# A change to a kernel

A Trainium2 kernel in raw Bass. Each change is traced through the code before it is run; then its result is given, and at the end why.

## The inputs

From the reference program:

~~~python
D_MODEL = 1024
BATCH = 1
SEQ = 1024
DEPTH = 1
DEC_BATCH = 8
DEC_SEQ = 4
PAST_LEN = 1024
PAGE_SIZE = 128
HEAD_DIM = 64
A_HEADS = 8
A_KV_HEADS = 2
A_GROUP = A_HEADS // A_KV_HEADS
IDX_HEADS = 8
IDX_DIM = 64
TOPK_MAX = 256
B_HEADS = 4
N_GROUPS = 3
DILATED_GROUPS = ((128, 1), (512, 4), (2048, 16))
MEM_TOKENS = 256
MEM_HEADS = 4
D_FF = ((8 * D_MODEL // 3 + 255) // 256) * 256
ROPE_THETA = 10000.0
RMS_EPS = 1e-6
BLOCK_Q = 128
A_Q = A_HEADS * HEAD_DIM
A_KV = A_KV_HEADS * HEAD_DIM
IDX_Q = IDX_HEADS * IDX_DIM
B_W = B_HEADS * HEAD_DIM
MEM_W = MEM_HEADS * HEAD_DIM
IN_SPLITS = (A_Q, A_KV, A_KV, IDX_Q, IDX_DIM, IDX_HEADS) + (B_W,) * (3 * N_GROUPS) + (D_MODEL, D_MODEL)
D_IN = sum(IN_SPLITS)
SPLIT_OFFSETS = tuple(int(c) for c in np.cumsum(IN_SPLITS)[:-1])
ATTN_SCALE = HEAD_DIM ** -0.5
IDX_SCALE = (IDX_HEADS * IDX_DIM) ** -0.5
kernel_name = "hybrid_dsa_dilated_gated_decoder_step"
~~~

The reference program's inputs, by name, type and shape:

~~~text
x_prompt: float32 [1, 1024, 1024]
x_sample: float32 [8, 4, 1024]
mem_prompt: float32 [1, 256, 1024]
cache_attn_kv: float32 [1, 80, 128, 2, 2, 64]
cache_idx_k: float32 [1, 80, 128, 64]
cache_win1_kv: float32 [1, 8, 128, 2, 4, 64]
cache_win2_kv: float32 [1, 8, 512, 2, 4, 64]
cache_win3_kv: float32 [1, 8, 1024, 2, 4, 64]
cache_mem_kv: float32 [1, 8, 256, 2, 4, 64]
page_table: int32 [8, 8]
g_mix: float32 [1, 1024]
w_in: float32 [1, 1024, 5704]
w_br_a: float32 [1, 512, 1024]
w_br_b: float32 [1, 256, 1024]
w_out: float32 [1, 1024, 1024]
g_mem: float32 [1, 1024]
w_mem_q: float32 [1, 1024, 256]
w_mem_kv: float32 [1, 1024, 512]
w_mem_o: float32 [1, 256, 1024]
g_ffn: float32 [1, 1024]
w_ffn_in: float32 [1, 1024, 5632]
w_ffn_out: float32 [1, 2816, 1024]
g_final: float32 [1024]
~~~

## The kernel

This version passes the check below. Parts that the changes do not touch are left out, as marked.

~~~python
import numpy as np
import concourse.bass as bass
from concourse import mybir
from contextlib import ExitStack
F32 = mybir.dt.float32
F32R = mybir.dt.float32r
I32 = mybir.dt.int32
ALU = mybir.AluOpType
ACT = mybir.ActivationFunctionType
AX = mybir.AxisListType.X
P = 128
D = 1024
KC = D // P
SEQ = 1024
NT = SEQ // P
DB, DS = 8, 4
NS = DB * DS
T = SEQ + NS
TILES = NT + 1
TP = TILES * P
THIRD = T // 3
PAST, PAGE = 1024, 128
NPG = PAST // PAGE
HD = 64
AH, AKV = 8, 2
IH = 8
BH = 4
# ... lines 28 to 83 left out
def constants():
    c = {}
    c["ident"] = np.eye(P, dtype=np.float32)
    half = HD // 2
# ... lines 88 to 128 left out
def project_and_select(nc, d, sel, spare):
    ctx = ExitStack()
    with ctx:
# ... lines 132 to 140 left out
        ident = sb("ident1", [P, P])
# ... lines 142 to 169 left out
        probs = flat_rope[:, 512:1024]
# ... lines 171 to 173 left out
        logit_t = flat_qi[:, 2048:2048 + 3 * P].rearrange("p (g c) -> p g c", c=P)
# ... lines 175 to 206 left out
        s_row = sem("s_row")
# ... lines 208 to 218 left out
        s_max = sem("s_max")
# ... lines 220 to 311 left out
        with nc.Block() as block:
# ... lines 313 to 413 left out
            def _(act):
                def split_hi(n, j):
                    f = 2 * n + j
                    w = COLS[n][2]
                    act.wait_ge(s_raw[f % RAW], 16 * (f // RAW + 1))
                    if n >= 2:
                        act.wait_ge(s_z, FIRST_STEP[n - 1])
                    act.activation(w_hi[:, n % 2, 4 * j:4 * j + 4, 0:w], w_raw[:, f % RAW, :, 0:w], ACT.Copy).then_inc(s_whi, 1)
# ... lines 422 to 593 left out
            def _(pool):
                def split_lo(n, j):
                    f = 2 * n + j
                    w = COLS[n][2]
                    pool.wait_ge(s_whi, f + 1)
                    pool.tensor_tensor(w_lo[:, n % 2, 4 * j:4 * j + 4, 0:w], w_raw[:, f % RAW, :, 0:w],
                                       w_hi[:, n % 2, 4 * j:4 * j + 4, 0:w].bitcast(F32), ALU.subtract).then_inc(s_wlo, 1)
# ... lines 601 to 792 left out
            def _(pe):
# ... lines 794 to 850 left out
                def dot_pair(p):
# ... lines 852 to 856 left out
                    for c in range(0, n, 512):
                        w = min(512, n - c)
                        for e in range(2):
                            lo = e * HD
# ... lines 861 to 986 left out
def attend_window(nc, d, m_in, w_raw):
    ctx = ExitStack()
    with ctx:
        sb, ps, sem = alloc(nc, ctx)
        ident = sb("ident2", [P, P])
# ... lines 992 to 995 left out
        probs = sb("probs", [P, 3, 1024])
        probs_t = sb("probs_t", [P, 2, 1024])
        p_s = ps("p_s", [P, 2, 1024])
        p_t = ps("p_t", [P, 2, 512])
        p_o = ps("p_o", [P, 512])
        p_x = ps("p_x", [P, 512])
# ... lines 1002 to 1008 left out
        s_exp = sem("w_exp")
# ... lines 1010 to 1025 left out
        with nc.Block() as block:
# ... lines 1027 to 1110 left out
            def _(pe):
# ... lines 1112 to 1118 left out
                def logits(j):
# ... lines 1120 to 1124 left out
                    for h in range(BH):
                        lo = (h % 2) * HD
# ... lines 1127 to 1201 left out
def attend_sparse(nc, d, sel, oa, kv_pages):
    ctx = ExitStack()
    with ctx:
        sb, ps, sem = alloc(nc, ctx)
        ident = sb("ident_a", [P, P])
# ... lines 1207 to 1226 left out
        p_s = ps("pa_s", [P, 2, 512])
        p_o = ps("pa_o", [P, 2, 512])
        p_m = ps("pa_m", [P, 2, 512])
        p_t = ps("pa_t", [P, 2, 512])
# ... lines 1231 to 1237 left out
        s_row = [sem(f"a_row{u}") for u in range(2)]
        s_v = [sem(f"a_v{u}") for u in range(2)]
# ... lines 1240 to 1247 left out
        s_exp = sem("a_exp")
# ... lines 1249 to 1259 left out
        with nc.Block() as block:
            @block.sync
            def _(sp):
                def load_tile(i):
# ... lines 1264 to 1266 left out
                    queries = rows[:, 0:512].rearrange("p (h e) -> p h e", h=AH)
# ... lines 1268 to 1361 left out
            def _(dve):
                done = [0]
                def take(t):
# ... lines 1365 to 1385 left out
                    if kind == "q":
                        lo = q_st[HD:P, i % 3, 4 * c:4 * c + 4, :]
# ... lines 1388 to 1514 left out
def attend_sample_a(nc, d, sel, oa, ob, kv_pages, spare):
    ctx = ExitStack()
    with ctx:
        sb, ps, sem = alloc(nc, ctx)
        ident = sb("ident3", [P, P])
# ... lines 1520 to 1522 left out
        low = sb("low", [P, NT, 2, BH])
# ... lines 1524 to 1530 left out
        k_t = sb("k_t", [P, 2, PAST])
# ... lines 1532 to 1536 left out
        probs = sb("probs3", [P, 9 * P])
# ... lines 1538 to 1541 left out
        p_x = ps("p_x3", [P, 2, 512])
        p_s = ps("p_s3", [P, 2, 512])
        p_n = ps("p_n3", [P, 512])
        p_o = ps("p_o3", [P, 512])
        p_t = ps("p_t3", [P, 2, 512])
# ... lines 1547 to 1550 left out
        s_q = sem("b_q")
# ... lines 1552 to 1562 left out
        s_kt = sem("b_kt")
        s_ktev = sem("b_ktev")
        s_qk = sem("b_qk")
        s_sm = sem("b_sm")
        s_exp = sem("b_exp")
# ... lines 1568 to 1575 left out
        s_olo = sem("b_olo")
        s_obs = sem("b_obs")
        with nc.Block() as block:
# ... lines 1579 to 1603 left out
            def _(act):
# ... lines 1605 to 1610 left out
                for b in range(DB):
# ... lines 1612 to 1615 left out
                    if b % 4 == 3:
                        u = b // 4
                        act.wait_ge(s_sm, u + 1)
                        act.activation(probs[:, 0:NKS], probs[:, 0:NKS], ACT.Exp, scale=-1.0, bias=st[:, u, 0:1],
                                       accum_out=st[:, u, 1:2]).then_inc(s_exp, 1)
# ... lines 1621 to 1625 left out
                for i in range(NT):
                    act.wait_ge(s_ct, i + 1)
                    act.activation(ob[0][:, :, i * P:(i + 1) * P], p_t[:, i % 2, 0:256].rearrange("p (a c) -> p a c", a=2), ACT.Copy).then_inc(s_chi, 1)
                act.wait_ge(s_ot, 1)
                act.activation(oa[0][:, :, SEQ:T], p_n[:, 0:4 * NS].rearrange("p (a c) -> p a c", a=4), ACT.Copy).then_inc(s_ohi, 1)
            @block.gpsimd
            def _(pool):
                pool.memset(v_new[:, :], 0.0).then_inc(s_pad, 1)
                pool.memset(probs[:, NKS:9 * P], 0.0).then_inc(s_pad, 1)
            @block.vector
            def _(dve):
# ... lines 1637 to 1642 left out
                dve.wait_ge(s_q, 48)
# ... lines 1644 to 1664 left out
                def soft(u):
# ... lines 1666 to 1670 left out
                    dve.tensor_reduce(st[:, u, 0:1], probs[:, 0:NKS], AX, ALU.min).then_inc(s_sm, 1)
                def out(u):
                    dve.wait_ge(s_exp, u + 1)
# ... lines 1674 to 1692 left out
                for i in range(NT):
                    dve.wait_ge(s_chi, i + 1)
                    dve.tensor_tensor(ob[1][:, :, i * P:(i + 1) * P], p_t[:, i % 2, 0:256].rearrange("p (a c) -> p a c", a=2),
                                      ob[0][:, :, i * P:(i + 1) * P].bitcast(F32), ALU.subtract).then_inc(s_clo, 1)
# ... lines 1697 to 1702 left out
            def _(pe):
                pe.wait_ge(s_const, 48)
                pe.wait_ge(s_q, 48)
# ... lines 1706 to 1709 left out
                pe.transpose(p_x[:, 1, 0:NS], k_new[:, :], ident[0:NS, 0:NS]).then_inc(s_qt, 1)
                def kv_of(b):
                    return kv_pages[:, b, :, :] if b < PAGED else kv_late[:, b - PAGED, :, :]
                def turn_keys(b):
                    if b >= PAGED:
                        pe.wait_ge(s_kv[b - PAGED], 16 * NPG)
                    if b:
                        pe.wait_ge(s_ktev, b)
# ... lines 1718 to 1721 left out
                    t.then_inc(s_kt, 1)
                def values(u):
                    for c in range(3):
                        pe.wait_ge(s_exp, u + 1)
# ... lines 1726 to 1742 left out
                for b in range(DB):
# ... lines 1744 to 1753 left out
                    pe.wait_ge(s_ktev, b + 1)
# ... lines 1755 to 1778 left out
def mem_project(nc, d, km_t, vm, m_in, w_raw):
    ctx = ExitStack()
    with ctx:
        sb, ps, sem = alloc(nc, ctx)
        ident = sb("ident5", [P, P])
# ... lines 1784 to 1793 left out
        s_hi = sem("m_hi_s")
        s_lo = sem("m_lo_s")
# ... lines 1796 to 1799 left out
        s_kt = sem("m_kt")
        s_ktev = sem("m_ktev")
        s_out = sem("m_out")
        with nc.Block() as block:
# ... lines 1804 to 1812 left out
            def _(act):
# ... lines 1814 to 1818 left out
                a.then_inc(s_hi, 1)
# ... lines 1820 to 1823 left out
                act.wait_ge(s_kt, 1)
                act.activation(km_t[:, :, :].rearrange("p c k -> p (c k)"), p_k[:, :], ACT.Copy).then_inc(s_ktev, 1)
            @block.vector
            def _(dve):
                for u in range(2):
                    dve.wait_ge(s_whi, u + 1)
                    dve.tensor_tensor(w_lo[:, 4 * u:4 * u + 4, :], w_raw[:, 4 * u:4 * u + 4, :], w_hi[:, 4 * u:4 * u + 4, :].bitcast(F32), ALU.subtract).then_inc(s_wlo, 1)
                dve.wait_ge(s_hi, 1)
# ... lines 1832 to 1834 left out
                a.then_inc(s_lo, 1)
            @block.tensor
            def _(pe):
# ... lines 1838 to 1842 left out
                pe.wait_ge(s_lo, 1)
# ... lines 1844 to 1853 left out
                t.then_inc(s_kt, 1)
class InverseRoot:
    def __init__(self, name, sem, inv, p_sum, p_inv, ones, ident, st):
        self.inv, self.p_sum, self.p_inv, self.ones, self.ident, self.st = inv, p_sum, p_inv, ones, ident, st
        self.s_sum, self.s_mean, self.s_root, self.s_col, self.s_wide, self.s_inv = (sem(f"{name}_{x}") for x in ("sum", "mn", "root", "col", "wide", "inv"))
# ... lines 1859 to 1863 left out
    def tensor_wide(self, pe):
        pe.wait_ge(self.s_col, 1)
        for i in range(TILES):
            r = NS if i == NT else P
            if i == NT:
                pe.wait_ge(self.s_inv, 1)
# ... lines 1870 to 1884 left out
    def scalar_wide(self, act):
        for c in range(3):
            w = min(512, T - 512 * c)
            act.wait_ge(self.s_wide, c + 1)
            act.activation(self.inv[:, 512 * c:512 * c + w], self.p_inv[c % 2][:, 0:w], ACT.Copy).then_inc(self.s_inv, 1)
def merge(nc, d, oa, ob, h_t, n, inv, w_first, gains):
    ctx = ExitStack()
    with ctx:
        sb, ps, sem = alloc(nc, ctx)
        ident = sb("ident6", [P, P])
# ... lines 1895 to 1903 left out
        p_x = ps("p_x6", [P, 2, 512])
# ... lines 1905 to 1927 left out
        with nc.Block() as block:
            @block.sync
            def _(sp):
                sp.dma_start(ident[:, :], d["ident"]).then_inc(s_const, 16)
                def load_w(m):
# ... lines 1933 to 1935 left out
                    if m < KC:
                        cols = slice(m * P, (m + 1) * P)
                        sp.dma_start(w_raw[:, m % 2, 0:4, :], d["w_br_a"][0, :, cols].rearrange("(k p) c -> p k c", p=P)).then_inc(s_w[m % 2], 16)
                        sp.dma_start(w_raw[:, m % 2, 4:6, :], d["w_br_b"][0, :, cols].rearrange("(k p) c -> p k c", p=P)).then_inc(s_w[m % 2], 16)
                    else:
                        cols = slice((m - KC) * P, (m - KC + 1) * P)
# ... lines 1942 to 1955 left out
                for s in range(NBR):
# ... lines 1957 to 1959 left out
                    elif s % 2 and 2 <= (s + 1) // 2 < TILES:
# ... lines 1961 to 1973 left out
            def _(act):
                def split_hi(m):
                    act.wait_ge(s_w[m % 2], 32 * (m // 2 + 1))
                    if m >= 2:
                        act.wait_ge(s_y, 3 * (m - 1))
                    k = 6 if m < KC else KC
                    act.activation(w_hi[:, m % 2, 0:k, :], w_raw[:, m % 2, 0:k, :], ACT.Copy).then_inc(s_whi, 1)
                def take_x(i):
                    r = NS if i == NT else P
                    act.wait_ge(s_xt, i + 1)
                    act.activation(h_t[:, 0:4, i * P:i * P + r], p_x[:, 0, :].rearrange("p (k c) -> p k c", c=P)[:, :, 0:r], ACT.Copy).then_inc(s_xa, 1)
                split_hi(0)
                split_hi(1)
                for s, (m, t) in enumerate(steps):
# ... lines 1988 to 2002 left out
                    if t == 2 and m + 2 < 2 * KC:
                        split_hi(m + 2)
# ... lines 2005 to 2014 left out
            def _(dve):
                def split_lo(m):
                    dve.wait_ge(s_whi, m + 1)
                    k = 6 if m < KC else KC
                    dve.tensor_tensor(w_lo[:, m % 2, 0:k, :], w_raw[:, m % 2, 0:k, :], w_hi[:, m % 2, 0:k, :].bitcast(F32), ALU.subtract).then_inc(s_wlo, 1)
                def y_low(s):
                    m, t = steps[s]
                    dve.wait_ge(s_yhi, s + 1)
                    dve.tensor_tensor(n[1][:, m, t * THIRD:(t + 1) * THIRD], prod[:, s % 2, 0, :],
                                      n[0][:, m, t * THIRD:(t + 1) * THIRD].bitcast(F32), ALU.subtract).then_inc(s_ylo, 1)
                def take_x(i):
                    r = NS if i == NT else P
                    dve.wait_ge(s_xt, i + 1)
                    dve.tensor_copy(h_t[:, 4:8, i * P:i * P + r], p_x[:, 1, :].rearrange("p (k c) -> p k c", c=P)[:, :, 0:r]).then_inc(s_xd, 1)
                split_lo(0)
                split_lo(1)
                for s, (m, t) in enumerate(steps):
# ... lines 2032 to 2050 left out
                    if t == 2 and m + 2 < 2 * KC:
                        split_lo(m + 2)
            @block.tensor
            def _(pe):
                pe.wait_ge(s_const, 16)
                def turn_x(i):
# ... lines 2057 to 2061 left out
                    for k in range(KC):
                        x = pe.transpose(p_x[:, k // 4, k % 4 * P:k % 4 * P + r], x_in[i % 2][0:r, k * P:(k + 1) * P], ident[0:r, 0:r])
                    x.then_inc(s_xt, 1)
                for s, (m, t) in enumerate(steps):
# ... lines 2066 to 2075 left out
                    c = slice(t * THIRD, (t + 1) * THIRD)
# ... lines 2077 to 2085 left out
def attend_mem(nc, d, km_t, vm, h_t, n, inv_in, inv_out, w_first, gains):
    ctx = ExitStack()
    with ctx:
        sb, ps, sem = alloc(nc, ctx)
        ident = sb("ident7", [P, P])
# ... lines 2091 to 2094 left out
        qm_t = sb("qm_t", [P, 2, T])
        om = [sb(f"om_{x}", [P, 2, T], F32R) for x in ("hi", "lo")]
        probs = sb("probs7", [P, 2, D])
        probs_t = sb("probs_t7", [P, 2, D])
        om_row = sb("om_row", [P, 2, 256])
        top = sb("top7", [P, 2, BH])
        den = sb("den7", [P, 4, BH])
        rden = sb("rden7", [P, 2, BH])
        k_in = sb("k_in7", [P, 2, 2, 256])
        v_s = sb("v_s7", [P, DB, 2, 256])
        k_t = sb("k_t7", [P, 2, 512])
        q_bd = sb("q_bd7", [P, 2, P])
        logit_t = sb("logit_t7", [P, 2, P])
        probs_s = sb("probs_s7", [P, 256])
        probs_st = sb("probs_st7", [P, 2, P])
        st = sb("st7", [P, 4])
        acc = inv_out
        sq = probs_t[:, :, :].rearrange("p a b -> p (a b)")[:, 0:T].rearrange("p (a c) -> p a c", a=3)
        p_s = ps("p_s7", [P, 4, 512])
        p_t = ps("p_t7", [P, 2, 512])
        p_o = ps("p_o7", [P, 512])
        p_x = ps("p_x7", [P, 512])
# ... lines 2117 to 2120 left out
        s_q = sem("f_q")
        s_qev = sem("f_qev")
        s_pad = sem("f_pad")
        s_bd = sem("f_bd")
        s_k = [sem(f"f_k{u}") for u in range(2)]
        s_v = sem("f_v")
        s_kt = sem("f_kt")
        s_ktev = sem("f_ktev")
        s_g = sem("f_g")
        s_gev = sem("f_gev")
        s_r = sem("f_r")
        s_smax = sem("f_smax")
        s_snm = sem("f_snm")
        s_se = sem("f_se")
        s_srd = sem("f_srd")
        s_spn = sem("f_spn")
        s_spt = sem("f_spt")
        s_sptev = sem("f_sptev")
        s_spv = sem("f_spv")
        s_shi = sem("f_shi")
        s_slo = sem("f_slo")
        s_qk = sem("f_qk")
        s_max = sem("f_max")
        s_nm = sem("f_nm")
        s_exp = sem("f_exp")
# ... lines 2146 to 2150 left out
        s_row = sem("f_row")
        s_ot = sem("f_ot")
        s_ohi = sem("f_ohi")
        s_olo = sem("f_olo")
        s_y = sem("f_y")
        s_h = sem("f_h")
        s_sq = sem("f_sq")
        s_acc = sem("f_acc")
        s_hi = sem("f_hi")
        s_lo = sem("f_lo")
        s_nhi = sem("f_nhi")
        s_nlo = sem("f_nlo")
# ... lines 2163 to 2168 stand in the diff
            @block.sync
            def _(sp):
                sp.dma_start(ident[:, :], d["ident"]).then_inc(s_const, 16)
                sp.dma_start(ones[:, :], d["ones"][:, 0:2]).then_inc(s_const, 16)
                for b in range(DB):
                    if b >= 2:
                        sp.wait_ge(s_kt, b - 1)
                    src = d["cache_mem_kv"][b].rearrange("(a p) c -> p a c", p=P)
                    sp.dma_start(k_in[:, b % 2, :, :], src[:, :, 0:256]).then_inc(s_k[b % 2], 16)
                    sp.dma_start(v_s[:, b, :, :], src[:, :, 256:512]).then_inc(s_v, 16)
# ... lines 2179 to 2184 left out
                    sp.dma_start(w_first[:, D * e:D * e + D].rearrange("p (k c) -> p k c", k=KC), win[:, :, DFF * e:DFF * e + P]).then_inc(s_first, 16)
                sp.wait_ge(s_first, 32)
            @block.scalar
            def _(act):
                def split_hi(f):
                    u = f % 2
                    if f >= 2:
# ... lines 2192 to 2207 stand in the diff
                    act.wait_ge(s_kt, b + 1)
                    if b >= 2:
                        act.wait_ge(s_g, b - 1)
                    act.activation(k_t[:, b % 2, :], p_t[:, b % 2, :], ACT.Copy).then_inc(s_ktev, 1)
                act.wait_ge(s_g, DB)
# ... lines 2213 to 2218 stand in the diff
                        act.wait_ge(s_pt, i + 1)
                        if i >= 2:
                            act.wait_ge(s_pv, i - 1)
                        act.activation(probs_t[:, i % 2, 0:512], p_t[:, 0, :], ACT.Copy).then_inc(s_ptA, 1)
                    i = it - 1
                    if 0 <= i < NT:
                        act.wait_ge(s_nm, i + 1)
# ... lines 2226 to 2248 stand in the diff
                    h = h_t[:, m, x]
                    act.activation(n[0][:, m, x], h, ACT.Copy, scale=gains[:, 1, m:m + 1]).then_inc(s_nhi, 1)
                    if m == 0:
                        act.activation(acc[:, x], h, ACT.Square).then_inc(s_sq, 1)
                    else:
                        c = s - t - 1
                        if c >= 3:
# ... lines 2256 to 2258 left out
            def _(pool):
                pool.memset(q_bd[:, :, :], 0.0).then_inc(s_pad, 1)
# ... lines 2261 to 2266 left out
                        pool.wait_ge(s_acc, done)
                    a = acc[:, t * THIRD:(t + 1) * THIRD]
                    pool.tensor_tensor(a, a, sq[:, done % 3, :], ALU.add).then_inc(s_acc, 1)
                    done += 1
            @block.vector
            def _(dve):
                def split_lo(f):
# ... lines 2274 to 2315 stand in the diff
                        dve.wait_ge(s_pv, i + 1)
                        dve.reciprocal(den[:, i % 4, :], den[:, i % 4, :]).then_inc(s_rd, 1)
                        dve.wait_ge(s_rd, i + 1)
                        if i >= 2:
                            dve.wait_ge(s_ot, i - 1)
                        dve.tensor_tensor(om_row[:, i % 2, :].rearrange("p (h e) -> p h e", h=BH), p_o[:, 0:256].rearrange("p (h e) -> p h e", h=BH),
                                          den[:, i % 4, :].unsqueeze(2).broadcast_to([P, BH, HD]), ALU.mult).then_inc(s_row, 1)
                    i = it - 2
                    if 0 <= i < NT:
                        dve.wait_ge(s_pt, i + 1)
                        if i >= 2:
                            dve.wait_ge(s_pv, i - 1)
                        dve.tensor_copy(probs_t[:, i % 2, 512:1024], p_t[:, 1, :]).then_inc(s_ptD, 1)
                    i = it
                    if i < NT:
                        dve.wait_ge(s_qk, i + 1)
# ... lines 2332 to 2340 stand in the diff
                        dve.tensor_tensor(om[1][:, :, i * P:(i + 1) * P], p_x[:, 0:256].rearrange("p (a c) -> p a c", a=2),
                                          om[0][:, :, i * P:(i + 1) * P].bitcast(F32), ALU.subtract).then_inc(s_olo, 1)
                def next_low(s):
                    m, t = outs[s]
                    x = slice(t * THIRD, (t + 1) * THIRD)
# ... lines 2346 to 2360 stand in the diff
                    dve.tensor_tensor(h, h, p_s[:, s % 4, 0:THIRD], ALU.add).then_inc(s_h, 1)
                    if 0 < s <= KC:
# ... lines 2363 to 2420 stand in the diff
                    if 0 <= i < NT:
                        pe.wait_ge(s_row, i + 1)
# ... lines 2423 to 2429 stand in the diff
                    i = it - 1
                    if 0 <= i < NT:
                        pe.wait_ge(s_exp, i + 1)
                        if i:
                            pe.wait_ge(s_ptA, i)
                            pe.wait_ge(s_ptD, i)
                        for c in range(8):
                            m = pe.transpose(p_t[:, c // 4, c % 4 * P:(c % 4 + 1) * P], probs[:, i % 2, c * P:(c + 1) * P], ident[:, :])
                        m.then_inc(s_pt, 1)
                    i = it - 2
                    if 0 <= i < NT:
                        pe.wait_ge(s_ptA, i + 1)
# ... lines 2442 to 2472 stand in the diff
                        for p, (a, b) in enumerate(((w_hi, om[0]), (w_hi, om[1]), (w_lo, om[0]))):
                            y = pe.matmul(p_s[:, s % 4, 0:THIRD], a[:, w], b[:, k, x], start=(k == 0 and p == 0), stop=(k == 1 and p == 2))
                    y.then_inc(s_y, 1)
def feed_forward(nc, d, h_t, n, inv, w_first, gains):
    ctx = ExitStack()
    with ctx:
        sb, ps, sem = alloc(nc, ctx)
        ident = sb("ident8", [P, P])
# ... lines 2481 to 2496 left out
        root = InverseRoot("g_r", sem, inv, p_y[:, 0, :], [p_y[:, 1, :], p_y[:, 0, :]], ones, ident, sb("root8", [P, 3, TILES]))
# ... lines 2498 to 2500 left out
        s_half = [sem(f"g_half{x}") for x in ("hi", "lo")]
# ... lines 2502 to 2505 left out
        s_ghi, s_glo, s_ohi, s_olo = sem("g_ghi"), sem("g_glo"), sem("g_ohi"), sem("g_olo")
# ... lines 2507 to 2513 left out
        s_t, s_sq, s_mean, s_root, s_inv, s_n = sem("g_t"), sem("g_sq"), sem("g_mean"), sem("g_root"), sem("g_inv"), sem("g_n")
# ... lines 2515 to 2537 left out
        with nc.Block() as block:
            @block.sync
            def _(sp):
                win = d["w_ffn_in"][0].rearrange("(k p) c -> p k c", p=P)
                def load(j, u, slot):
# ... lines 2543 to 2548 left out
                    if u:
                        for v in range(2):
                            if not pair_is(j, 0):
                                sp.wait_ge(s_ohi, 2 * j - 1 + v)
                                sp.wait_ge(s_olo, 2 * j - 1 + v)
# ... lines 2554 to 2557 left out
                sp.wait_ge(s_olo, 2 * PAIRS)
# ... lines 2559 to 2566 left out
            def _(act):
# ... lines 2568 to 2584 left out
                def step(j, u, slot):
# ... lines 2586 to 2590 left out
                    for t in range(3):
# ... lines 2592 to 2594 left out
                        act.activation(a_hi[:, slot, t, :], prod[:, (u + t) % 2, :], ACT.Copy).then_inc(s_ahi, 1)
                split_gate(0, 0)
                root.scalar_root(act)
                root.scalar_wide(act)
# ... lines 2599 to 2608 left out
            def _(dve):
                def split_first():
                    dve.wait_ge(s_half[0], 1)
                    dve.tensor_tensor(g_lo[:, 0, 0, :], g_raw[0][:, 0, :], g_hi[:, 0, 0, :].bitcast(F32), ALU.subtract).then_inc(s_half[1], 1)
                    dve.wait_ge(s_ghi, 1)
                    dve.tensor_tensor(g_lo[:, 0, 1, :], g_raw[0][:, 1, :], g_hi[:, 0, 1, :].bitcast(F32), ALU.subtract).then_inc(s_glo, 1)
                def late_low(m, t):
                    x = slice(t * THIRD, (t + 1) * THIRD)
                    dve.scalar_tensor_tensor(out=n[1][:, m, x], in0=h_t[:, m, x], scalar=gains[:, 1, m:m + 1], in1=n[0][:, m, x].bitcast(F32),
                                             op0=ALU.mult, op1=ALU.subtract).then_inc(s_low, 1)
                def split_gate(f, u):
                    dve.wait_ge(s_ghi, f + 1)
                    dve.tensor_tensor(g_lo[:, u, :, :], g_raw[u][:, :, :], g_hi[:, u, :, :].bitcast(F32), ALU.subtract).then_inc(s_glo, 1)
                def split_out(j):
                    for u in range(2):
                        dve.wait_ge(s_ohi, 2 * j + u + 1)
                        dve.tensor_tensor(o_lo[:, u, :], o_raw[:, u, :], o_hi[:, u, :].bitcast(F32), ALU.subtract).then_inc(s_olo, 1)
# ... lines 2626 to 2632 left out
                def step(j, u, slot):
# ... lines 2634 to 2638 left out
                    for t in range(3):
                        x = slice(t * THIRD, (t + 1) * THIRD)
# ... lines 2641 to 2654 left out
                        dve.tensor_tensor(a_lo[:, slot, t, :], prod[:, (u + t) % 2, :], a_hi[:, slot, t, :].bitcast(F32), ALU.subtract).then_inc(s_alo, 1)
# ... lines 2656 to 2661 left out
                root.vector(dve)
                dve.wait_ge(root.s_inv, 3)
# ... lines 2664 to 2668 left out
                def out_row(i):
                    r = NS if i == NT else P
                    dve.wait_ge(s_root, i + 1)
                    dve.reciprocal(stat[0:r, i, 3:4], stat[0:r, i, 2:3]).then_inc(s_inv, 1)
                    dve.wait_ge(s_inv, i + 1)
# ... lines 2674 to 2687 left out
            def _(pe):
                def gate_up(j, u):
                    f = 2 * j + u
                    if first(j, u):
                        for half in s_half:
                            pe.wait_ge(half, 1)
# ... lines 2694 to 2696 left out
                    for t in range(3):
                        if not first(j, u):
                            pe.wait_ge(s_up, 3 * f + t - 2)
                        elif t:
                            pe.wait_ge(s_low, KC * t)
                        for e in range(2):
# ... lines 2703 to 2705 left out
                            for k in range(KC):
                                w = slice(k * P, (k + 1) * P)
# ... lines 2708 to 2711 left out
                        if first(j, u) and t == 0:
                            pe.wait_ge(s_id, 32)
                            root.tensor_sum(pe)
                        if first(j, u) and t == 1:
                            root.tensor_wide(pe)
                def out(j, parity, order):
                    pe.wait_ge(s_ohi, 2 * j + 2)
                    pe.wait_ge(s_olo, 2 * j + 2)
                    pe.wait_ge(s_alo, 6 * j + 6)
                    for q, (m, t) in enumerate(order):
                        if not (pair_is(j, 0) and q < 2):
                            pe.wait_ge(s_h, OUTS * j + q - 1)
                        w = slice(m * P, (m + 1) * P)
# ... lines 2725 to 2740 left out
                def step(j, u, slot):
                    gate_up(j, u)
                    if u == 0 and not pair_is(j, 0):
                        out(j - 1, 1 - slot, each)
                steps(pe, step)
                out(PAIRS - 1, (PAIRS - 1) % 2, last)
def run_phases(nc, d):
    with ExitStack() as outer:
        def on(stack, name, shape, dt=F32, side="left"):
            return stack.enter_context(nc.sbuf_tensor(name, shape, dt, side=side))
        with ExitStack() as mixers:
            with ExitStack() as choice:
# ... lines 2753 to 2755 left out
                inv_ffn = on(outer, "inv_ffn", [P, T])
# ... lines 2757 to 2763 left out
                oa = [on(mixers, f"oa_{x}", [P, 4, T], F32R) for x in ("hi", "lo")]
                kv_pages = on(choice, "kv_pages", [P, PAGED, NPG, 2 * P], side="right")
                attend_sparse(nc, d, sel, oa, kv_pages)
                ob = [on(mixers, f"ob_{x}", [P, 2, T], F32R) for x in ("hi", "lo")]
# ... lines 2768 to 2835 left out
~~~

## The check

Each version is built for the chip and then run in the instruction-level simulator with its race detector on. The run must end, and the outputs must be finite and agree with the reference within bounds. A version can fail by a data race, a semaphore race, a deadlock, NaN or inf, wrong values, a read of memory that it has not written, or a refusal by the build. The simulator fills memory that was never written with NaN and refuses most reads of bytes that still belong to an earlier tile.

## Change 1, to the kernel above

~~~diff
--- before.py
+++ after.py
@@ -2163,6 +2163,9 @@
         s_first = sem("f_first")
         root = InverseRoot("f_n", sem, inv_in, p_x, [p_t[:, 0, :], p_t[:, 1, :]], ones, ident, sb("root7", [P, 3, TILES]))
         NQ = 6
+        THIRDS = (2, 0, 1)
+        MEM_FROM = 3
+        ready = [-(-(t + 1) * THIRD // P) for t in range(2)] + [NT]
         outs = [(m, t) for t in range(3) for m in range(KC)]
         LAST = NT + 4
         with nc.Block() as block:
@@ -2192,16 +2195,16 @@
                         act.wait_ge(s_w[u], 16)
                         act.wait_ge(s_q, NQ)
                     act.activation(w_hi[:, D * u:D * u + D], w_raw[:, D * u:D * u + D], ACT.Copy).then_inc(s_whi, 1)
-                def high(t):
-                    x = slice(t * THIRD, (t + 1) * THIRD)
+                def high(j):
+                    x = slice(THIRDS[j] * THIRD, (THIRDS[j] + 1) * THIRD)
                     for k in range(KC):
-                        if t == 0 and k == 4:
+                        if j == 0 and k == 4:
                             split_hi(1)
                         act.activation(n[0][:, k, x], h_t[:, k, x], ACT.Copy, scale=gains[:, 0, k:k + 1]).then_inc(s_hi, 1)
                 split_hi(0)
                 high(0)
+                high(1)
                 root.scalar_root(act)
-                high(1)
                 root.scalar_wide(act)
                 high(2)
                 for b in range(DB):
@@ -2213,6 +2216,16 @@
                 act.activation(logit_t[:, :, :], p_x[:, 0:256].rearrange("p (a c) -> p a c", a=2), ACT.Copy).then_inc(s_gev, 1)
                 act.wait_ge(s_snm, 1)
                 act.activation(probs_s[:, :], p_x[:, 256:512], ACT.Exp, scale=ATT_SCALE, bias=st[:, 1:2], accum_out=st[:, 2:3]).then_inc(s_se, 1)
+                def sample_weights():
+                    act.wait_ge(s_spt, 1)
+                    act.activation(probs_st[:, :, :], p_x[:, 0:256].rearrange("p (a c) -> p a c", a=2), ACT.Copy).then_inc(s_sptev, 1)
+                def sample_rows():
+                    act.wait_ge(s_spv, 1)
+                    for c in range(2):
+                        for half in range(2):
+                            r = HD * half
+                            e = act.activation(om[0][r:r + HD, c, SEQ:T], p_o[r:r + HD, c * P + 2 * c + half:(c + 1) * P:BH], ACT.Copy)
+                    e.then_inc(s_shi, 1)
                 for it in range(LAST):
                     i = it - 2
                     if 0 <= i < NT:
@@ -2226,23 +2239,19 @@
                         if i >= 2:
                             act.wait_ge(s_pt, i - 1)
                         for h in range(BH):
-                            e = act.activation(probs[:, i % 2, h * 256:(h + 1) * 256], p_s[:, i % 2 * 2 + h % 2, h // 2 * 256:h // 2 * 256 + 256], ACT.Exp,
+                            e = act.activation(probs[:, i % 2, h * 256:(h + 1) * 256], p_s[:, (i + 1) % 2 * 2 + h % 2, h // 2 * 256:h // 2 * 256 + 256], ACT.Exp,
                                                scale=ATT_SCALE, bias=top[:, i % 2, h:h + 1], accum_out=den[:, i % 4, h:h + 1])
                         e.then_inc(s_exp, 1)
+                    if it == 1:
+                        sample_weights()
+                    if it == 2:
+                        sample_rows()
+                    if it in (4, 6):
+                        split_hi(it // 2)
                     i = it - 3
                     if 0 <= i < NT:
                         act.wait_ge(s_ot, i + 1)
                         act.activation(om[0][:, :, i * P:(i + 1) * P], p_x[:, 0:256].rearrange("p (a c) -> p a c", a=2), ACT.Copy).then_inc(s_ohi, 1)
-                split_hi(2)
-                split_hi(3)
-                act.wait_ge(s_spt, 1)
-                act.activation(probs_st[:, :, :], p_x[:, 0:256].rearrange("p (a c) -> p a c", a=2), ACT.Copy).then_inc(s_sptev, 1)
-                act.wait_ge(s_spv, 1)
-                for c in range(2):
-                    for half in range(2):
-                        r = HD * half
-                        e = act.activation(om[0][r:r + HD, c, SEQ:T], p_o[r:r + HD, c * P + 2 * c + half:(c + 1) * P:BH], ACT.Copy)
-                e.then_inc(s_shi, 1)
                 for s, (m, t) in enumerate(outs):
                     act.wait_ge(s_h, s + 1)
                     x = slice(t * THIRD, (t + 1) * THIRD)
@@ -2274,42 +2283,53 @@
                     u = f % 2
                     dve.wait_ge(s_whi, f + 1)
                     dve.tensor_tensor(w_lo[:, D * u:D * u + D], w_raw[:, D * u:D * u + D], w_hi[:, D * u:D * u + D].bitcast(F32), ALU.subtract).then_inc(s_wlo, 1)
-                def low(t):
-                    x = slice(t * THIRD, (t + 1) * THIRD)
+                def low(j):
+                    x = slice(THIRDS[j] * THIRD, (THIRDS[j] + 1) * THIRD)
                     for k in range(KC):
-                        if t == 0 and k == 4:
+                        if j == 0 and k == 4:
                             split_lo(1)
-                        dve.wait_ge(s_hi, t * KC + k + 1)
+                        dve.wait_ge(s_hi, j * KC + k + 1)
                         dve.scalar_tensor_tensor(out=n[1][:, k, x], in0=h_t[:, k, x], scalar=gains[:, 0, k:k + 1], in1=n[0][:, k, x].bitcast(F32),
                                                  op0=ALU.mult, op1=ALU.subtract).then_inc(s_lo, 1)
                 def queries(s):
-                    t, c = s // 2, s % 2
+                    t, c = THIRDS[s // 2], s % 2
                     x = slice(t * THIRD, (t + 1) * THIRD)
                     dve.wait_ge(s_q, s + 1)
                     dve.wait_ge(root.s_inv, 3)
                     dve.tensor_tensor(qm_t[:, c, x], p_s[:, s % 4, 0:THIRD], inv_in[:, x], ALU.mult).then_inc(s_qev, 1)
                 split_lo(0)
                 low(0)
+                low(1)
                 root.vector(dve)
-                low(1)
-                low(2)
-                for s in range(NQ):
-                    queries(s)
+                queries(0)
+                queries(1)
                 dve.wait_ge(s_pad, 1)
-                dve.wait_ge(s_qev, NQ)
+                dve.wait_ge(s_qev, 2)
                 for c in range(2):
                     for half in range(2):
                         r = HD * half
                         e = dve.tensor_copy(q_bd[r:r + HD, c, 2 * c + half:P:BH], qm_t[r:r + HD, c, SEQ:T])
                 e.then_inc(s_bd, 1)
+                low(2)
+                for s in range(2, NQ - 1):
+                    queries(s)
                 dve.wait_ge(s_r, 1)
                 dve.tensor_reduce(st[:, 0:1], p_x[:, 256:512], AX, ALU.max).then_inc(s_smax, 1)
                 dve.wait_ge(s_smax, 1)
                 dve.tensor_scalar(st[:, 1:2], st[:, 0:1], -ATT_SCALE, None, ALU.mult).then_inc(s_snm, 1)
+                queries(NQ - 1)
                 dve.wait_ge(s_se, 1)
                 dve.reciprocal(st[:, 3:4], st[:, 2:3]).then_inc(s_srd, 1)
                 dve.wait_ge(s_srd, 1)
                 dve.tensor_scalar(probs_s[:, :], probs_s[:, :], st[:, 3:4], None, ALU.mult).then_inc(s_spn, 1)
+                def sample_low():
+                    dve.wait_ge(s_shi, 1)
+                    for c in range(2):
+                        for half in range(2):
+                            r = HD * half
+                            e = dve.tensor_tensor(om[1][r:r + HD, c, SEQ:T], p_o[r:r + HD, c * P + 2 * c + half:(c + 1) * P:BH],
+                                                  om[0][r:r + HD, c, SEQ:T].bitcast(F32), ALU.subtract)
+                    e.then_inc(s_slo, 1)
                 for it in range(LAST):
                     i = it - 3
                     if 0 <= i < NT:
@@ -2332,9 +2352,13 @@
                         if i >= 2:
                             dve.wait_ge(s_exp, i - 1)
                         dve.tensor_reduce(rden[:, i % 2, :].rearrange("p (a c) -> p c a", a=2),
-                                          p_s[:, i % 2 * 2:i % 2 * 2 + 2, :].rearrange("p a (c k) -> p a c k", c=2), AX, ALU.max).then_inc(s_max, 1)
+                                          p_s[:, (i + 1) % 2 * 2:(i + 1) % 2 * 2 + 2, :].rearrange("p a (c k) -> p a c k", c=2), AX, ALU.max).then_inc(s_max, 1)
                         dve.wait_ge(s_max, i + 1)
                         dve.tensor_scalar(top[:, i % 2, :], rden[:, i % 2, :], -ATT_SCALE, None, ALU.mult).then_inc(s_nm, 1)
+                    if it == 2:
+                        sample_low()
+                    if it in (4, 6):
+                        split_lo(it // 2)
                     i = it - 3
                     if 0 <= i < NT:
                         dve.wait_ge(s_ohi, i + 1)
@@ -2346,15 +2370,6 @@
                     dve.wait_ge(s_nhi, s + 1)
                     dve.scalar_tensor_tensor(out=n[1][:, m, x], in0=h_t[:, m, x], scalar=gains[:, 1, m:m + 1], in1=n[0][:, m, x].bitcast(F32),
                                              op0=ALU.mult, op1=ALU.subtract).then_inc(s_nlo, 1)
-                split_lo(2)
-                split_lo(3)
-                dve.wait_ge(s_shi, 1)
-                for c in range(2):
-                    for half in range(2):
-                        r = HD * half
-                        e = dve.tensor_tensor(om[1][r:r + HD, c, SEQ:T], p_o[r:r + HD, c * P + 2 * c + half:(c + 1) * P:BH],
-                                              om[0][r:r + HD, c, SEQ:T].bitcast(F32), ALU.subtract)
-                e.then_inc(s_slo, 1)
                 for s, (m, t) in enumerate(outs):
                     h = h_t[:, m, t * THIRD:(t + 1) * THIRD]
                     dve.wait_ge(s_y, s + 1)
@@ -2363,58 +2378,83 @@
                         next_low(s - 1)
             @block.tensor
             def _(pe):
+                def turn_mem(b):
+                    pe.wait_ge(s_k[b % 2], 16 * (b // 2 + 1))
+                    if b >= 2:
+                        pe.wait_ge(s_ktev, b - 1)
+                    else:
+                        pe.wait_ge(root.s_inv, 3)
+                    for a in range(2):
+                        for c in range(2):
+                            x = pe.transpose(p_t[:, b % 2, (2 * a + c) * P:(2 * a + c + 1) * P], k_in[:, b % 2, a, c * P:(c + 1) * P], ident[:, :])
+                    x.then_inc(s_kt, 1)
+                def dot_mem(b):
+                    if b == 0:
+                        pe.wait_ge(s_bd, 1)
+                    pe.wait_ge(s_ktev, b + 1)
+                    for a in range(2):
+                        for c in range(2):
+                            x = pe.matmul(p_x[:, a * P + 16 * b:a * P + 16 * b + 16], k_t[:, b % 2, (2 * a + c) * P:(2 * a + c + 1) * P],
+                                          q_bd[:, c, 16 * b:16 * b + 16], start=(c == 0), stop=(c == 1))
+                    x.then_inc(s_g, 1)
+                def turn_mem_logits():
+                    pe.wait_ge(s_gev, 1)
+                    for a in range(2):
+                        x = pe.transpose(p_x[:, 256 + a * P:256 + (a + 1) * P], logit_t[:, a, :], ident[:, :])
+                    x.then_inc(s_r, 1)
+                def turn_mem_weights():
+                    pe.wait_ge(s_spn, 1)
+                    for a in range(2):
+                        x = pe.transpose(p_x[:, a * P:(a + 1) * P], probs_s[:, a * P:(a + 1) * P], ident[:, :])
+                    x.then_inc(s_spt, 1)
+                def mem_values():
+                    pe.wait_ge(s_sptev, 1)
+                    pe.wait_ge(s_v, 16 * DB)
+                    for b in range(DB):
+                        for c in range(2):
+                            for a in range(2):
+                                x = pe.matmul(p_o[:, c * P + 16 * b:c * P + 16 * b + 16], v_s[:, b, a, c * P:(c + 1) * P],
+                                              probs_st[:, a, 16 * b:16 * b + 16], start=(a == 0), stop=(a == 1))
+                    x.then_inc(s_spv, 1)
                 for s in range(NQ):
-                    t, c = s // 2, s % 2
+                    t, c = THIRDS[s // 2], s % 2
                     if s >= 4:
                         pe.wait_ge(s_qev, s - 3)
                     for k in range(KC):
                         if c == 0:
-                            if t == 0 and k % 4 == 0:
+                            if s == 0 and k % 4 == 0:
                                 pe.wait_ge(s_wlo, k // 4 + 1)
-                            pe.wait_ge(s_lo, KC * t + k + 1)
+                            pe.wait_ge(s_lo, KC * (s // 2) + k + 1)
                         w = slice(k * 256 + c * P, k * 256 + (c + 1) * P)
                         x = slice(t * THIRD, (t + 1) * THIRD)
                         for p, (a, b) in enumerate(((w_hi, n[0]), (w_hi, n[1]), (w_lo, n[0]))):
                             m = pe.matmul(p_s[:, s % 4, 0:THIRD], a[:, w], b[:, k, x], start=(k == 0 and p == 0), stop=(k == KC - 1 and p == 2))
-                    m.then_inc(s_q, 1)
-                    if s == 1:
+                        if k == KC - 1:
+                            m.then_inc(s_q, 1)
+                        slot = KC * (s - MEM_FROM) + k
+                        if 0 <= slot < 2 * DB:
+                            if slot % 2 == 0:
+                                turn_mem(slot // 2)
+                            elif slot >= 3:
+                                dot_mem((slot - 3) // 2)
+                        elif slot == 2 * DB:
+                            dot_mem(DB - 1)
+                        elif slot == 2 * DB + 4:
+                            turn_mem_logits()
+                    if s == 0:
                         pe.wait_ge(s_const, 32)
                         root.tensor_sum(pe)
-                    if s == 2:
+                    if s == 1:
                         root.tensor_wide(pe)
-                pe.wait_ge(root.s_inv, 3)
-                for b in range(DB + 1):
-                    if b < DB:
-                        pe.wait_ge(s_k[b % 2], 16 * (b // 2 + 1))
-                        if b >= 2:
-                            pe.wait_ge(s_ktev, b - 1)
-                        for a in range(2):
-                            for c in range(2):
-                                x = pe.transpose(p_t[:, b % 2, (2 * a + c) * P:(2 * a + c + 1) * P], k_in[:, b % 2, a, c * P:(c + 1) * P], ident[:, :])
-                        x.then_inc(s_kt, 1)
-                    if b:
-                        if b == 1:
-                            pe.wait_ge(s_bd, 1)
-                        pe.wait_ge(s_ktev, b)
-                        q = slice(16 * (b - 1), 16 * b)
-                        for a in range(2):
-                            for c in range(2):
-                                x = pe.matmul(p_x[:, a * P + 16 * (b - 1):a * P + 16 * b], k_t[:, (b - 1) % 2, (2 * a + c) * P:(2 * a + c + 1) * P],
-                                              q_bd[:, c, q], start=(c == 0), stop=(c == 1))
-                        x.then_inc(s_g, 1)
-                pe.wait_ge(s_gev, 1)
-                for a in range(2):
-                    x = pe.transpose(p_x[:, 256 + a * P:256 + (a + 1) * P], logit_t[:, a, :], ident[:, :])
-                x.then_inc(s_r, 1)
-                pe.wait_ge(s_qev, NQ)
                 for it in range(LAST):
                     i = it
                     if i < NT:
+                        pe.wait_ge(s_qev, NQ if i else 4)
                         if i >= 2:
                             pe.wait_ge(s_exp, i - 1)
                         for h in range(BH):
                             lo = h % 2 * HD
-                            m = pe.matmul(p_s[:, i % 2 * 2 + h % 2, h // 2 * 256:h // 2 * 256 + 256], qm_t[lo:lo + HD, h // 2, i * P:(i + 1) * P],
+                            m = pe.matmul(p_s[:, (i + 1) % 2 * 2 + h % 2, h // 2 * 256:h // 2 * 256 + 256], qm_t[lo:lo + HD, h // 2, i * P:(i + 1) * P],
                                           km_t[lo:lo + HD, h // 2, :], start=True, stop=True)
                         m.then_inc(s_qk, 1)
                     i = it - 3
@@ -2423,7 +2463,7 @@
                         if i:
                             pe.wait_ge(s_olo, i)
                         else:
-                            pe.wait_ge(s_se, 1)
+                            pe.wait_ge(s_sptev, 1)
                         for c in range(2):
                             m = pe.transpose(p_x[:, c * P:(c + 1) * P], om_row[:, i % 2, c * P:(c + 1) * P], ident[:, :])
                         m.then_inc(s_ot, 1)
@@ -2442,31 +2482,25 @@
                         pe.wait_ge(s_ptD, i + 1)
                         if i:
                             pe.wait_ge(s_row, i)
+                        else:
+                            pe.wait_ge(s_slo, 1)
                         for h in range(BH):
                             for a in range(2):
                                 m = pe.matmul(p_o[:, h * HD:(h + 1) * HD], probs_t[:, i % 2, h * 256 + a * P:h * 256 + (a + 1) * P],
                                               vm[:, a, h * HD:(h + 1) * HD], start=(a == 0), stop=(a == 1))
                         m.then_inc(s_pv, 1)
-                pe.wait_ge(s_spn, 1)
-                pe.wait_ge(s_olo, NT)
-                for a in range(2):
-                    x = pe.transpose(p_x[:, a * P:(a + 1) * P], probs_s[:, a * P:(a + 1) * P], ident[:, :])
-                x.then_inc(s_spt, 1)
-                pe.wait_ge(s_sptev, 1)
-                pe.wait_ge(s_v, 16 * DB)
-                pe.wait_ge(s_row, NT)
-                for b in range(DB):
-                    for c in range(2):
-                        for a in range(2):
-                            x = pe.matmul(p_o[:, c * P + 16 * b:c * P + 16 * b + 16], v_s[:, b, a, c * P:(c + 1) * P],
-                                          probs_st[:, a, 16 * b:16 * b + 16], start=(a == 0), stop=(a == 1))
-                x.then_inc(s_spv, 1)
+                    if it == 0:
+                        turn_mem_weights()
+                    if it == 1:
+                        mem_values()
                 pe.wait_ge(s_whi, 4)
                 pe.wait_ge(s_wlo, 4)
-                pe.wait_ge(s_slo, 1)
+                pe.wait_ge(s_exp, NT)
                 for s, (m, t) in enumerate(outs):
                     if s >= 4:
                         pe.wait_ge(s_h, s - 3)
+                    if m == 0:
+                        pe.wait_ge(s_olo, ready[t])
                     x = slice(t * THIRD, (t + 1) * THIRD)
                     for k in range(2):
                         w = slice(k * D + m * P, k * D + (m + 1) * P)
~~~

### Trace

1. Hunks in order.
- New constants: `THIRDS`, `MEM_FROM`, `ready`.
- ACT: `high(j)` is permuted and `high(1)` now precedes `scalar_root`. `sample_weights` and `sample_rows` move into the tile loop at it=1 and it=2, and `split_hi(2)` and `split_hi(3)` move to it=4 and it=6. Exp reads p_s at `(i + 1) % 2 * 2`.
- DVE: `low(j)` is permuted. `queries` is split as 0,1 / 2..4 / 5, and the q_bd copies move up after `s_qev` 2. `sample_low` is at it=2, `split_lo` at it=4 and it=6, and the max uses the swapped p_s banks.
- PE: memory-sample work is interleaved in the query loop. `tensor_sum` follows s=0 and `tensor_wide` follows s=1. Tile 0 waits `s_qev` 4. `turn_mem_weights` is at it=0 and `mem_values` at it=1. PV(0) waits `s_slo`, and the out loop waits `s_exp` NT plus `s_olo` `ready[t]`.

2. Constants. THIRD = 1056/3 = 352. `-(t + 1) * THIRD // P` floors -352/128 to -3 and -704/128 to -6, so ready = [3, 6, 8]. Three tiles cover 384 columns ≥ 352; six cover 768 ≥ 704; eight reach 1024. Columns 1024:1056 come from the sample path.

3. Query inputs. j=0 is third 2, columns 704:1056. PE at s=0 waits `s_wlo` 1 at k=0 and 2 at k=4, and `s_lo` 1..8. s=1 is the same third and needs no more. s=2 waits `s_lo` 9..16 and s=4 waits 17..24. DVE waits `s_hi` j*8+k+1, which matches ACT's order. `split_hi(1)` and `split_lo(1)` stay at k=4 of j=0. Consistent.

4. Does the root chain cycle? PE reaches `tensor_sum` after s=0, which needs `low(0)`. DVE enters `root.vector` after `low(1)`, which needs ACT `high(1)`, now ahead of `scalar_root`. PE s=1 needs nothing new, then `tensor_wide` waits `s_col`. ACT then runs `scalar_wide`, whose first copy satisfies the PE wait `s_inv` 1. `scalar_wide` does not depend on `high(2)`. The bodies of `tensor_sum` and `vector` are left out, but their relative order is kept and no cycle appears.

5. q_bd early. `queries(0)` and `queries(1)` write qm_t[:, 0 and 1, 704:1056], which includes SEQ:T, and `dve.wait_ge(s_qev, 2)` precedes the copies. They need `s_q` 2 and `s_inv` 3, neither of which needs `low(2)`. `s_pad` 1 still guards the memset. Fine.

6. Slots. s=3 gives 0..7, s=4 gives 8..15, s=5 gives 16..23. Even slots run `turn_mem(0..7)`. Odd slots 3..15 run `dot_mem(0..6)`, slot 16 runs `dot_mem(7)`, and slot 20 runs `turn_mem_logits`. Slots for s<3 are negative and match no branch. All eight batches occur once.

7. Deadlock in that interleave? `dot_mem(0)` at s=3 k=3 needs `s_bd`, posted before `low(2)`, and `s_ktev` 1, which ACT posts after `high(2)`. ACT's copy b waits `s_kt` b+1 (slot 2b) and `s_g` b-1 (slot 2b-1), both before the PE wait `s_ktev` b+1 at slot 2b+3. `turn_mem(2)` at slot 4 waits `s_ktev` 1. Last trip: `turn_mem(7)` at slot 14 waits `s_ktev` 6, and `dot_mem(7)` waits 8. SP's wait `s_kt` b-1 is met in turn. PE s=4 then waits `s_lo` 17, which DVE reaches after `s_bd`. No cycle.

8. Banks there. `turn_mem(0)` and `turn_mem(1)` wait `root.s_inv` 3, so ACT has finished with p_t; `dot_mem` writes p_x after the same wait, past the root's use. Each p_x group is two adjacent matmuls with start then stop, so a later bank clear breaks no open sum. The query groups are open in p_s banks, which are different from p_t and p_x; start clears bits only within its own bank, as the Trainium skill's PSUM page states. `m.then_inc(s_q, 1)` attaches to the last k=7 matmul, before helpers run.

9. Logits. ACT waits `s_g` 8, reads p_x[0:256], and posts `s_gev`; PE waits it before writing 256:512. DVE waits `s_r`, reached at s=5 k=4. Before that it runs `queries(4)`, needing `s_q` 5, already issued. PE s=5 needs only `s_qev` 2. DVE's max completes by `s_smax` before `s_snm` lets ACT exp read the bank. `queries(5)` waits `s_q` 6, which PE posts at k=7. Closed.

10. Can tile 0 overwrite query sums? Tile 0 uses banks 2,3, holding s=2,3, and waits `s_qev` 4. Its columns 0:128 lie in third 0, computed by exactly those steps. Tile 1 uses banks 0,1, holding s=4,5, and waits `s_qev` 6. Tile 2 returns to banks 2,3 and waits `s_exp` 1. DVE reads `(i + 1) % 2 * 2` through +2 and ACT the same pair, matching the PE write. The removed blanket `s_qev` wait is replaced.

11. Sample weights. PE it=0: `turn_mem_weights` waits `s_spn`, behind `s_se` and `s_srd`, so the exp read of p_x is over. DVE posts `s_spn` before its tile loop. ACT it=1 does exp(0), needing `s_nm` 1, then copies after `s_spt`. PE it=1 waits `s_exp` 1 for transposes and `s_sptev` in `mem_values`; ACT posts both in it=1. `s_v` 128 is the total of all eight loads. The next p_x writer, `ot(0)` at it=3, waits `s_sptev` in place of `s_se`. Good.

12. p_o. `mem_values` writes it at it=1 before any PV. ACT it=2 reads it after `s_spv`; DVE reads after `s_shi`, so ACT and DVE do not overlap. PV(0) at it=2 waits `s_slo`. Before `sample_low` DVE needs `s_qk` 3, which PE issues at the head of it=2 after `s_exp` 1; ACT's exp(1) before `sample_rows` needs `s_nm` 2 from DVE it=1. No circle.

13. Weight splits at it=4 and it=6. `split_hi(2)` waits `s_w[0]` 16 and `s_q` 6, so w_hi readers are done; `split_lo(2)` waits `s_whi` 3, inheriting this for w_lo. ACT has issued exp(3) first and DVE max(4) waits only for `s_qk` 5, behind `s_exp` 3. The w_raw reload lines on SP are left out.

14. Removed PE waits before outs: `s_spn`, `s_olo` NT, `s_sptev`, `s_v`, `s_row` NT, `s_slo`. `s_slo` was waited at PV(0). `s_exp` 8 frees all p_s banks, since each exp follows its max. om reads have `s_olo` 3, 6, 8, each following `s_ohi`. sq aliases probs_t: ACT writes squares only after its `s_ot` 8 wait, which follows `s_row` 8 and `s_pv` 8. At s≥4 p_s reuse keeps `s_h`. n[0] rewrites follow all query matmuls. Nothing is exposed.

15. The operands of moved instructions are the old ones, with unchanged shapes and engines; no tile is added. The riskiest new access is tile 0 writing p_s banks 2,3 before `queries(5)` is evacuated, closed by `pe.wait_ge(s_qev, NQ if i else 4)` with the swapped bank index. Residual risk sits in the omitted SP and root lines. The forecast is a pass.

Verdict before the run: it passes the check (chance of passing: 88 in 100).

### Result

The version passed the check. It also gave the right result on a Trainium2 chip.

## Why change 1 passed

A near version failed with a data race:

~~~text
PsumBankConflict: PSUM bank conflict (core 0): PE WRITE(p_s7) and the earlier DVE READ(p_s7) both use PSUM bank 0, partitions 0-31, and nothing orders them: the earlier instruction is DVE instruction #1352 and engine PE is only synchronized with DVE instructions through #1351.
Prior Instruction I-16019 : DVE TensorTensor wait:S[f_n_inv]>=3 out=[dt.float32@qm_t_set+352:[[2112, 128], [1, 352]]] in=[dt.float32@p_s7_set:[[2048, 128], [1, 352]], dt.float32@inv_mem_set+352:[[1056, 128], [1, 352]]] op=AluOpType.mult  update:S[f_qev]++1
[cut]
~~~

From that version to this one:

~~~diff
--- before.py
+++ after.py
@@ -2240,5 +2240,5 @@
                             act.wait_ge(s_pt, i - 1)
                         for h in range(BH):
-                            e = act.activation(probs[:, i % 2, h * 256:(h + 1) * 256], p_s[:, i % 2 * 2 + h % 2, h // 2 * 256:h // 2 * 256 + 256], ACT.Exp,
+                            e = act.activation(probs[:, i % 2, h * 256:(h + 1) * 256], p_s[:, (i + 1) % 2 * 2 + h % 2, h // 2 * 256:h // 2 * 256 + 256], ACT.Exp,
                                                scale=ATT_SCALE, bias=top[:, i % 2, h:h + 1], accum_out=den[:, i % 4, h:h + 1])
                         e.then_inc(s_exp, 1)
@@ -2353,5 +2353,5 @@
                             dve.wait_ge(s_exp, i - 1)
                         dve.tensor_reduce(rden[:, i % 2, :].rearrange("p (a c) -> p c a", a=2),
-                                          p_s[:, i % 2 * 2:i % 2 * 2 + 2, :].rearrange("p a (c k) -> p a c k", c=2), AX, ALU.max).then_inc(s_max, 1)
+                                          p_s[:, (i + 1) % 2 * 2:(i + 1) % 2 * 2 + 2, :].rearrange("p a (c k) -> p a c k", c=2), AX, ALU.max).then_inc(s_max, 1)
                         dve.wait_ge(s_max, i + 1)
                         dve.tensor_scalar(top[:, i % 2, :], rden[:, i % 2, :], -ATT_SCALE, None, ALU.mult).then_inc(s_nm, 1)
@@ -2450,10 +2450,10 @@
                     i = it
                     if i < NT:
-                        pe.wait_ge(s_qev, 4 if i < 2 else NQ)
+                        pe.wait_ge(s_qev, NQ if i else 4)
                         if i >= 2:
                             pe.wait_ge(s_exp, i - 1)
                         for h in range(BH):
                             lo = h % 2 * HD
-                            m = pe.matmul(p_s[:, i % 2 * 2 + h % 2, h // 2 * 256:h // 2 * 256 + 256], qm_t[lo:lo + HD, h // 2, i * P:(i + 1) * P],
+                            m = pe.matmul(p_s[:, (i + 1) % 2 * 2 + h % 2, h // 2 * 256:h // 2 * 256 + 256], qm_t[lo:lo + HD, h // 2, i * P:(i + 1) * P],
                                           km_t[lo:lo + HD, h // 2, :], start=True, stop=True)
                         m.then_inc(s_qk, 1)
~~~

The easiest place to break was tile 0's logits, which now start before all six query sums have left `p_s`. `queries(s)` reads bank `s % 4`: s=2,3 sit in banks 2,3 and s=4,5 in banks 0,1. In this version tile 0 writes `(i + 1) % 2 * 2 + h % 2`, banks 2,3, after `pe.wait_ge(s_qev, NQ if i else 4)` has asked for four evacuations. Those cover s=0..3, including columns 0:352, of which tile 0 reads 0:128. Tile 1 takes banks 0,1 and waits for all six.

The near version placed tile 0 at `i % 2 * 2`, banks 0,1, with a wait of only 4. The message names the read: output `qm_t_set+352` and input `p_s7_set` at offset 0 make it `queries(4)`, third 1, c=0, bank 0. PE was ordered only through #1351, likely `queries(3)`. The PE write is likely tile 0's first logits matmul, since the message gives it no id.

The code fixes the banks and counts. The rule that a PE write and a DVE read of one bank and quadrant need an order comes from the message and from the Trainium skill's PSUM page. The `ACT.Exp` and `ALU.max` reads moved to the same pair.

The trace in hindsight. Step 10 decided it, with the right banks and counts; step 15 names the access that the near version breaks.

Step 9 is false in "PE s=5 needs only `s_qev` 2": in that step PE also waits for `s_ktev` 8 in `dot_mem(7)` and `s_gev` 1 in `turn_mem_logits`. Step 13 is false in "waits only for `s_qk` 5": `dve.wait_ge(s_exp, i - 1)` also asks for `s_exp` 3. Step 7's "slot 2b+3" fails for b=7, where `dot_mem(7)` runs at slot 16. None of these adds a cycle.

Step 4 leans on the left-out root bodies, step 13 on unseen SP loads, step 14 on unseen `sq` lines. The pass settles those doubts for the simulator, and the chip gave the right result.

To carry over. When a PE stage is let start after fewer evacuations of a shared PSUM ring, map each evacuation to its bank and check that the stage's first write lands only in banks that the lowered count has freed, with every reader moved to the same banks.
